# A change to a kernel

A Trainium2 kernel in Tile. Each change is traced through the code before it is run; then its result is given, and at the end why.

## The inputs

From the reference program:

~~~python
D_MODEL = 1024
BATCH = 1
SEQ = 2048
DEPTH = 2
GRID_W = 64
CTX_LEN = 256
N_MIXERS = 3
NORM_EPS = 1e-6
A_WIDTH = 2 * D_MODEL
A_CHUNK = 128
A_GROUPS = 8
B_WIDTH = 2 * D_MODEL
B_WINDOWS = (2, 4, 8, 16)
B_GROUP_W = B_WIDTH // len(B_WINDOWS)
C_HEAD_DIM = 64
C_Q_HEADS = D_MODEL // C_HEAD_DIM
C_KV_HEADS = C_Q_HEADS // 4
C_GROUP = C_Q_HEADS // C_KV_HEADS
C_QW = C_Q_HEADS * C_HEAD_DIM
C_KVW = C_KV_HEADS * C_HEAD_DIM
C_WINDOW = 128
C_BLOCK = 128
ROPE_THETA = 10000.0
kernel_name = 'hybrid_gmlp_pool_swa_prefix_dit'
_first_inputs = setup_inputs
_narrow_inputs = setup_inputs
~~~

The reference program's inputs, by name, type and shape:

~~~text
x: float32 [1, 2048, 1024]
c: float32 [1, 1024]
ctx: float32 [1, 256, 1024]
c_ctx: float32 [1024]
ada_w: float32 [2, 1024, 3072]
ada_b: float32 [2, 3072]
norm_g: float32 [2, 1024]
final_g: float32 [1024]
gmlp_w_in: float32 [1, 1024, 6144]
gmlp_vnorm_g: float32 [1, 2048]
gmlp_vnorm_b: float32 [1, 2048]
gmlp_w_s: float32 [1, 8, 128, 128]
gmlp_b_s: float32 [1, 8, 128]
gmlp_w_out: float32 [1, 2048, 1024]
pool_w_in: float32 [1, 1024, 4096]
pool_w_grp: float32 [1, 4, 512, 512]
pool_scale: float32 [1, 2048]
pool_w_out: float32 [1, 2048, 1024]
attn_w_in: float32 [0, 1024, 2560]
attn_sink: float32 [0, 16]
attn_w_out: float32 [0, 1024, 1024]
~~~

## The kernel

This version passes the check below. Parts that the changes do not touch are left out, as marked.

~~~python
from collections import deque
from contextlib import ExitStack
from functools import partial
import numpy as np
import concourse.bass as bass
import concourse.tile as tile
from concourse import mybir
from concourse.masks import make_identity
from concourse._compat import with_exitstack
F32 = mybir.dt.float32
F32R = mybir.dt.float32r
AF = mybir.ActivationFunctionType
ALU = mybir.AluOpType
P = 128
D = 1024
L = 2048
KD = D // P
NC = 16
TB = 512
W2 = 2 * TB
WIN = (2, 4, 8, 16)
# ... lines 22 to 28 stand in the diff
    def __init__(self):
        self.jobs, self.ready, self.loaded, self.made, self.ahead = [], {}, 0, 0, 3
    def add(self, *jobs):
        self.jobs.extend(jobs)
        return list(range(len(self.jobs) - len(jobs), len(self.jobs)))
    def make(self, n=1):
        for _ in range(n):
            while self.loaded < min(len(self.jobs), self.made + 1 + self.LEAD):
                load = self.jobs[self.loaded][0]
                if load is not None:
                    load()
                self.loaded += 1
            if self.made < len(self.jobs):
                self.ready[self.made] = self.jobs[self.made][1]()
                self.made += 1
    def get(self, i):
        self.make(max(0, i + self.ahead + 1 - self.made))
        return self.ready[i]
@with_exitstack
def hybrid_kernel(ctx: ExitStack, tc: tile.TileContext, a: dict):
    nc = tc.nc
# ... lines 50 to 56 stand in the diff
    wf_d = dram.tile([8, 2, P, 2, 4, P], F32, name="wf_d")
# ... lines 58 to 69 stand in the diff
    wk = None
    WK = {}
    def work(tag, width=512):
        return wk.tile([P, WK[tag][0]], F32, name=tag, tag=tag, bufs=WK[tag][1])[:, 0:width]
    def bank(name="ps"):
        return ps.tile([P, 512], F32, name=name, tag="ps")
# ... lines 76 to 85 stand in the diff
    side = deque()
    def do_side(n=1000):
        for _ in range(min(n, len(side))):
            side.popleft()()
    st = Stream()
    def st_load(dst, src):
        st.last = nc.sync.dma_start(dst, src).ins
    def load(dst, src):
        with tc.issue_after(st.last):
            nc.sync.dma_start(dst, src)
# ... lines 96 to 103 stand in the diff
        return p
    def half_jobs(src, step=W2):
        box = []
        def load():
            box.append(raw_tile())
            for o in range(0, W2, step):
                st_load(box[0][:, o:o + step], src()[:, o:o + step])
        return (load, lambda: split(box[0][:, 0:512])), (None, lambda: split(box[0][:, 512:W2]))
    def halves(src, step=W2):
        return st.add(*half_jobs(src, step))
    ORDER = (1, 2, 4, 6, 7, 5, 3)
    def unit_jobs(q):
        m = {}
        def load():
            r1, r2 = r = [raw_tile(), raw_tile()]
            for kh in range(2):
                st_load(r[kh], q(kh))
            m["b"] = r1[:, 0:512], r1[:, 512:W2], r2[:, 0:512], r2[:, 512:W2]
# ... lines 122 to 125 left out
        def j4():
            b11, b12, b21, b22 = m["b"]
            nc.vector.tensor_sub(b11, b12, b11)
            m["t2"] = work("t2")
            nc.vector.tensor_sub(m["t2"], b22, b11)
            nc.vector.tensor_sub(b21, b21, m["t2"])
            return split(b21)
        def j7():
            b11, b12, b21, b22 = m["b"]
# ... lines 135 to 138 left out
    def unit_jobs_made(m, c, q):
        src = ((q, 0, 0), (q, 1, 0), (t_d, 1, 0), (t_d, 1, 1), (t_d, 0, 1), (t_d, 0, 0), (q, 1, 1))
        jobs, box = [], []
        for i, (t, kh, nh) in enumerate(src):
            o = (i % 2) * 512
            def load(i=i, o=o, t=t, kh=kh, nh=nh):
                if i % 2 == 0:
                    box.append(raw_tile())
                src = t_d[m, c, kh] if t is t_d else q(kh)
                st_load(box[-1][:, o:o + 512], src[:, nh * 512:nh * 512 + 512])
            jobs.append((load, lambda i=i, o=o: split(box[i // 2][:, o:o + 512])))
        return jobs
    def two_units(u, g, mixed):
        n = 3 if mixed else len(ORDER)
        i = st.add(*u[:n], *g[:n], *u[n:], *g[n:])
        m = len(ORDER) + n
        return dict(zip(ORDER, i[:n] + i[2 * n:m])), dict(zip(ORDER, i[n:2 * n] + i[m:]))
    def wf(c, kh):
        return wf_d[c, kh].rearrange("p h k n -> p (h k n)")
    def half_job(src):
        box = []
        def load():
            box.append(raw_tile()[:, 0:512])
            st_load(box[0], src())
        return st.add((load, lambda: split(box[0])))[0]
    def fusion_jobs(g):
        rhs, lhs = [], [[], []]
        for kh in range(2):
            for cc in range(4):
                if kh == 0 and cc % 2 == 0:
# ... lines 169 to 178 stand in the diff
        def load():
            box.append(work("s"))
            st_load(box[0], y_d[c, :, b * TB:(b + 1) * TB])
        return load, lambda: split(box[0])
    def c_jobs(y, w):
        jobs = []
        for c in range(0, NC, 2):
            h = [half_jobs(lambda c=c: w[c]) for c in (c, c + 1)]
            i = st.add(y(c), h[0][0], y(c + 1), h[1][0], h[0][1], h[1][1])
            jobs.append(((i[0], i[2]), (i[1], i[3]), (i[4], i[5])))
        return jobs
    def c0_jobs(b):
        return c_jobs(lambda c: y0_job(c, b), a["g_wo"])
    def y1_job(c, t0, n, pair):
        box = []
        def load():
            for src in (mx_d, gs_d):
                box.append(work("g", n))
                st_load(box[-1], src[c, :, t0:t0 + n])
        def make():
            mx, gs = box
            nc.vector.scalar_tensor_tensor(mx, mx, psc[:, c:c + 1], gs, ALU.mult, ALU.mult)
            p = pair()
            put(p, mx)
            return p
# ... lines 204 to 206 left out
    def c2_jobs(t0, n):
        held = []
        def y(c):
            def pair():
# ... lines 211 to 213 left out
                return part(held[c // 4], every, slice((c % 4) * 512, (c % 4) * 512 + n))
            return st.add(y1_job(c, t0, n, pair))
# ... lines 216 to 218 left out
        for c in range(NC):
            ys += y(c)
            ws[0] += w(c, 0)
        for c in range(NC):
# ... lines 223 to 235 stand in the diff
    FIRST = ((0, 508), (508, 508))
    jpg = [pg_jobs()]
    jc1 = [c1_jobs(*s) for s in FIRST]
# ... lines 239 to 246 stand in the diff
    nc.gpsimd.dma_start(smalls, a["smalls"])
    small, o = {}, 0
    for name, w in SMALL:
        small[name] = smalls[:, o:o + w]
        o += w
    c_sb, vg, vb, psc, fg = (small[n] for n in ("c", "vn_g", "vn_b", "pool_scale", "final_g"))
    ada_b = [small[f"ada_b{i}"] for i in range(2)]
    norm_g = [small[f"norm_g{i}"] for i in range(2)]
    ident = cst.tile([P, P], F32, name="ident")
# ... lines 256 to 262 stand in the diff
    warm = bank("warm")
    for i in range(10):
        nc.tensor.matmul(warm[:, 0:P], ones, ones, start=True, stop=True)
    th8 = cst.tile([P, KD], F32, name="th8")
    nc.scalar.activation(th8, c_sb, AF.Tanh, scale=0.5)
    cond = cst.tile([P, KD], F32, name="cond")
    nc.vector.scalar_tensor_tensor(cond, th8, 1.0, c_sb, ALU.add, ALU.mult)
# ... lines 270 to 272 left out
    def ahead(n, fetch, places=2):
        got = []
        def get(i):
            while len(got) < min(n, i + 1 + places):
                got.append(fetch(len(got)))
            return got[i]
        return get
    def ada_steps(i, g0, ng, raw, acc_tile):
        box = []
        cols = slice(g0 * P, (g0 + ng) * P)
        def fetch(k):
# ... lines 284 to 290 stand in the diff
            acc = box[0][:, 0:ng * P]
            r = row(k)
            if k == 0:
                nc.vector.tensor_scalar_mul(acc, r, cond[:, 0:1])
            else:
                nc.vector.scalar_tensor_tensor(acc, r, cond[:, k:k + 1], acc, ALU.mult, ALU.add)
        def last():
            acc = box[0]
# ... lines 299 to 306 left out
    def ada_late(i, *gs):
        return [f for g in gs for f in ada_steps(i, g, 4, lambda: work("x"), lambda: work("ra"))]
    def rsqrt(out, v, tmp):
        pw, cols = v.shape
        power = nc.gpsimd.tensor_tensor(out, v, nhalf[:pw, 0:cols], ALU.pow).ins
        nc.vector.tensor_mul(tmp, out, out)
        nc.vector.tensor_mul(tmp, tmp, v)
        nc.vector.tensor_scalar(tmp, tmp, -0.5, 1.5, ALU.mult, ALU.add)
        nc.vector.tensor_mul(out, out, tmp)
        return power
    class Rms:
# ... lines 318 to 362 left out
        def steps(self, row):
            def step(d):
                self.square(row(d), d == 0)
            return [partial(step, d) for d in range(KD)] + [self.root, self.diagonals, self.spread]
    def src0(b):
        return lambda d: a["xT"][d, :, b * TB:(b + 1) * TB]
    def src1(b):
        return lambda d: x1_d[d, :, b * TB:(b + 1) * TB]
    def fetched_rms(src, n, acc, sq, wait=0):
        rms = Rms(n, acc, sq)
        def fetch(d):
# ... lines 374 to 380 stand in the diff
                rms.square(x, True)
            else:
                nc.scalar.activation(x, x, AF.Square)
                nc.vector.tensor_add(rms.acc, rms.acc, x)
# ... lines 385 to 398 stand in the diff
            x = tile_of()
            load(x, self.src[half](d))
            return x
        def modulate(self, half, d, x):
            i = self.i
            nc.vector.tensor_mul(x, x, self.rms[half].out)
            nc.scalar.activation(x, x, AF.Identity, bias=mod[i][:, d:d + 1], scale=acol[i][:, d:d + 1])
        def half_steps(self, half, rows=None):
            row = rows.__getitem__ if rows is not None else ahead(KD, lambda d: self.fetch(half, d, lambda: work("g")))
            def step(d):
                x = row(d)
# ... lines 410 to 428 stand in the diff
                    self.modulate(j // 2, (j % 2) * 4 + k, x)
# ... lines 430 to 437 stand in the diff
            def two(k):
                h11, h12, h21, s = xs[k]
                nc.vector.tensor_sub(s, s, h11)
                put(self.quarter("S2", k), s)
                nc.vector.tensor_sub(h21, h11, h21)
                put(self.quarter("S3", k), h21)
            def three(k):
                h11, h12, h21, s = xs[k]
# ... lines 446 to 475 stand in the diff
    def unit(rows, idx, dest, done):
        o11, o12, o21, o22 = dest
        held = []
        def step(pn, pace=1):
            w = st.get(idx[pn])
            x = rows.operand(NAME[pn])
            b = bank("pu")
# ... lines 483 to 497 left out
            elif pn == 5:
                nc.vector.tensor_add(o22, o22, b)
                nc.vector.tensor_add(o12, o12, b)
                done(3)
            else:
                nc.vector.tensor_add(o12, o12, b)
                done(1)
# ... lines 505 to 529 stand in the diff
            for kh in range(2):
                for o in (0, 512):
                    box.append(work("g"))
                    load(box[-1], q(kh)[:, o:o + 512])
        def sums():
            b11, b12, b21, b22 = box
            nc.vector.tensor_sub(b11, b12, b11)
            nc.vector.tensor_sub(b12, b22, b12)
            nc.vector.tensor_sub(b22, b22, b11)
            nc.vector.tensor_sub(b21, b21, b22)
            for j in range(4):
                nc.gpsimd.dma_start(t_d[m, c, j // 2, :, (j % 2) * 512:(j % 2) * 512 + 512], box[j])
        return [fetch, sums]
# ... lines 543 to 579 stand in the diff
                nc.tensor.matmul(pw, ones, wsT[:, q * 512:q * 512 + 512], start=True, stop=True)
                for g in range(4 * q, 4 * q + 4):
                    for c in (2 * g, 2 * g + 1):
# ... lines 583 to 670 stand in the diff
        if d % 2 == 0 or not turns:
            nc.vector.scalar_tensor_tensor(x, po, g, x, ALU.mult, ALU.add)
        else:
            t = work("th", x.shape[1])
            nc.scalar.activation(t, po, AF.Copy, scale=g)
            nc.vector.tensor_add(x, x, t)
    def c_phase(jobs, t0, n, x_src, gate, tag, store):
        st.ahead = 4
# ... lines 679 to 685 stand in the diff
        for c2, (iy, *iw) in enumerate(jobs):
            for d in range(KD):
                if c2 == 0:
                    po.append(bank("po"))
                for j in range(2):
                    w, y = st.get(iw[d // 4][j]), st.get(iy[j])
                    mm3(po[d][:, 0:n], part(w, every, slice((d % 4) * P, (d % 4 + 1) * P)), y,
                        c2 + j == 0, c2 + j == NC // 2)
                if d % 4 == 3:
                    do_side(pace)
            if c2 == NC // 2 - 2:
                row(0)
        for d in range(KD):
            x = row(d)
            residual(d, x, po[d][:, 0:n], gate)
            nc.gpsimd.dma_start(store[d, :, t0:t0 + n], x)
    def c_phase0(b):
# ... lines 703 to 750 stand in the diff
    edge_l = cst.tile([P, 4, 8], F32, name="edge_l")
    edge_r = cst.tile([P, 4, 8], F32, name="edge_r")
    for i, w in enumerate(WIN):
# ... lines 754 to 757 left out
    def pool_steps(bb, c, pc):
        lo, no = (16, W2 - 8) if bb == 0 else (8, W2 + 8)
        gi = c // 4
        win = WIN[gi]
        box = [pc, 1, lo - win // 2 + 1, lo + no + win // 2 - 1]
        steps = []
        def add():
            cur, width, a0, a1 = box
            dst = work("sw", 1048)
            if width == 1:
                nc.vector.tensor_add(dst[:, a0:a1], cur[:, a0 - 1:a1 - 1], cur[:, a0:a1])
            else:
                hh = width // 2
                a0, a1 = a0 + hh, a1 - hh
                nc.vector.tensor_add(dst[:, a0:a1], cur[:, a0 - hh:a1 - hh], cur[:, a0 + hh:a1 + hh])
            box[:] = [dst, 2 * width, a0, a1]
        def last():
# ... lines 775 to 782 left out
            t0 = 0 if bb == 0 else W2 - 8
# ... lines 784 to 789 left out
    def b_phase1(bb, rows):
        st.ahead = 4
        for c in range(8):
# ... lines 793 to 800 left out
            def pooled(j):
                if j == 1 or j == 2:
                    i = j % 2
                    cc = c + 8 * i
# ... lines 805 to 811 left out
            def gate(j):
                cc, t0 = c + 8 * (j % 2), bb * W2 + (j // 2) * TB
                th = work("th")
# ... lines 815 to 826 left out
    for b in (2, 3):
        rms, steps = fetched_rms(src1(b), TB, "ra", "x", 8)
        rms1.append(rms)
        b_phase1_side += steps
    side.extend(b_phase1_side)
    b_phase1(0, rows)
    rows = Rows(1, [src1(2), src1(3)], rms1)
    wide = []
    def half_wide():
        if not wide:
# ... lines 837 to 843 stand in the diff
    c_phase(jc1[1], *FIRST[1], x1_d, mod[1], "g", x2_d)
    def final_steps(t0, n):
        src = lambda d: x2_d[d, :, t0:t0 + n]
        rms, steps = fetched_rms(src, n, "ra", "x", 5)
        def fetch(d):
            x = work("x", n)
            load(x, src(d))
            return x
        row = ahead(KD, fetch)
# ... lines 853 to 856 left out
    st.ahead = 4
    for j, (t0, n) in enumerate(LAST):
# ... lines 859 to 861 left out
        rms = Rms(n, "ra", "x")
        last = j == len(LAST) - 1
# ... lines 864 to 880 left out
        pause = [] if last else [lambda: None] * 3
        side.extend(pause + [rms.root] + pause + [rms.diagonals] + pause + [partial(rms.spread, last)]
                    + [partial(final_out, rms, xt[d], d, t0, n, engs[d % 2]) for d in range(KD)])
    do_side()
def _layouts(i):
    def cols(v):
        return v.reshape(-1, P).T
    w = i["gmlp_w_in"][0]
# ... lines 889 to 900 stand in the diff
        "pool_wpT": pw[:, 0:2048].T.reshape(4, 4, P, W2),
        "pool_grp": i["pool_w_grp"][0].reshape(4, 2, 2, P, 512).transpose(0, 1, 3, 2, 4).reshape(4, 2, P, W2),
        "p_wg": quarters(pw[:, 2048:4096]),
        "p_wo": i["pool_w_out"][0].reshape(NC, P, D),
# ... lines 905 to 929 left out
~~~

## The check

Each version is built for the chip and then run in the instruction-level simulator with its race detector on. The run must end, and the outputs must be finite and agree with the reference within bounds. A version can fail by a data race, a semaphore race, a deadlock, NaN or inf, wrong values, a read of memory that it has not written, or a refusal by the build. The simulator fills memory that was never written with NaN and refuses most reads of bytes that still belong to an earlier tile. Tile gives a tile its slot at its first write; tiles of one tag take their slots in the order in which the code first writes them, while other ready work may be reordered; a deadlock over slots is found when the kernel is built.

## Change 1, to the kernel above

~~~diff
--- before.py
+++ after.py
@@ -22,7 +22,7 @@
 EPS = 1e-6
 SMALL = (("c", KD), ("ada_b0", 24), ("ada_b1", 24), ("norm_g0", KD), ("norm_g1", KD),
          ("vn_g", NC), ("vn_b", NC), ("pool_scale", NC), ("final_g", KD))
-NPAIR = 10
+NPAIR = 9
 LAST = ((W2 - 8, 388), (W2 + 380, 388), (W2 + 768, 256))
 class Stream:
     LEAD = 4
@@ -50,7 +50,6 @@
     cst = ctx.enter_context(tc.tile_pool(name="cst", bufs=1))
     big = ctx.enter_context(tc.tile_pool(name="big", bufs=1))
     pair_pool = ctx.enter_context(tc.tile_pool(name="pair", bufs=NPAIR))
-    raw_pool = ctx.enter_context(tc.tile_pool(name="raw", bufs=4))
     sp = ctx.enter_context(tc.tile_pool(name="sp", bufs=2))
     ps = ctx.enter_context(tc.tile_pool(name="ps", bufs=8, space=bass.MemoryType.PSUM))
     dram = ctx.enter_context(tc.tile_pool(name="dram", bufs=1, space=bass.MemoryType.DRAM))
@@ -58,12 +57,11 @@
     t_d = dram.tile([2, 8, 2, P, W2], F32, name="t_d")
     x1_d = dram.tile([KD, P, L], F32, name="x1_d")
     x2_d = dram.tile([KD, P, W2], F32, name="x2_d")
-    s_d = dram.tile([NC, P, L], F32, name="s_d")
+    v_d = dram.tile([2, 8, P, 8, 2 * P], F32, name="v_d")
     y_d = dram.tile([NC, P, L], F32, name="y_d")
     mx_d = dram.tile([NC, P, L], F32, name="mx_d")
     gs_d = dram.tile([NC, P, L], F32, name="gs_d")
-    hs_d = dram.tile([4, 4, P, TB], F32, name="hs_d")
-    bt_d = dram.tile([P, L], F32, name="bt_d")
+    bt_d = dram.tile([8, P, 2 * P], F32, name="bt_d")
     BIG = {"A": 6, "V": 4, "Q": 2, "X": 2}
     def bigtile(tag, dtype=F32R, name="big"):
         return big.tile([P, W2 * 2], dtype, name=name, tag=tag, bufs=BIG[tag])
@@ -76,10 +74,10 @@
     def part(pair, *idx):
         return tuple(t[idx] for t in pair)
     every = slice(None)
-    def mm3(out, w, x, first, last):
-        nc.tensor.matmul(out, w[0], x[0], start=first, stop=False)
-        nc.tensor.matmul(out, w[0], x[1], start=False, stop=False)
-        nc.tensor.matmul(out, w[1], x[0], start=False, stop=last)
+    def mm3(out, w, x, first, last, onto=False):
+        nc.tensor.matmul(out, w[0], x[0], start=first and not onto, stop=False, skip_group_check=onto)
+        nc.tensor.matmul(out, w[0], x[1], start=False, stop=False, skip_group_check=onto)
+        nc.tensor.matmul(out, w[1], x[0], start=False, stop=last, skip_group_check=onto)
     def put(pair, src):
         nc.scalar.copy(pair[0], src)
         nc.vector.tensor_sub(pair[1], src, pair[0].bitcast(F32))
@@ -96,8 +94,9 @@
     def new_pair():
         return (pair_pool.tile([P, 512], F32R, name="whi", tag="whi"),
                 pair_pool.tile([P, 512], F32R, name="wlo", tag="wlo"))
+    RAW = {}
     def raw_tile():
-        return raw_pool.tile([P, W2], F32, name="raw", tag="raw")
+        return RAW["pool"].tile([P, W2], F32, name="raw", tag="raw")
     def split(src):
         p = new_pair()
         put(p, src)
@@ -169,10 +168,51 @@
                     rhs += halves(lambda cc=cc: a["pool_grp"][g, cc // 2], 512 if g == 0 and cc == 0 else W2)
                 lhs[kh].append(half_job(lambda kh=kh, cc=cc: a["pool_wpT"][g, cc, :, kh * 512:kh * 512 + 512]))
         return rhs, lhs
+    VORDER = (1, 2, 6, 7, 5, 3, 4)
     def v_jobs():
-        return [[j for i in range(4) for j in halves(lambda n=n, i=i: a["g_wv"][n, i])] for n in range(4)]
+        out = []
+        for n in range(2):
+            row, low, last = [None] * 4, [None] * 4, [None] * 4
+            both = []
+            def first(k, n=n, row=row):
+                def load():
+                    r = raw_tile()
+                    st_load(r, a["g_wv"][n, k])
+                    row[k] = r[:, 0:512], r[:, 512:W2]
+                return load, lambda: split(row[k][0])
+            def second(k, n=n, low=low, both=both):
+                def load():
+                    if k % 2 == 0:
+                        both.append(raw_tile())
+                    low[k] = both[-1][:, (k % 2) * 512:(k % 2) * 512 + 512]
+                    st_load(low[k], a["g_wv"][n, k + 4, :, 0:512])
+                return load, lambda: split(low[k])
+            def sixth(k, n=n, row=row, low=low, last=last):
+                def load():
+                    last[k] = work("s")
+                    st_load(last[k], a["g_wv"][n, k + 4, :, 512:W2])
+                def make():
+                    b11, b12 = row[k]
+                    nc.vector.tensor_sub(b11, b12, b11)
+                    t2 = work("t2")
+                    nc.vector.tensor_sub(t2, last[k], b11)
+                    nc.vector.tensor_sub(low[k], low[k], t2)
+                    return split(t2)
+                return load, make
+            def seventh(k, row=row, last=last):
+                def make():
+                    b12 = row[k][1]
+                    nc.vector.tensor_sub(b12, last[k], b12)
+                    return split(b12)
+                return None, make
+            made = {1: first, 2: second, 6: sixth, 7: seventh,
+                    5: lambda k, row=row: (None, lambda: split(row[k][0])),
+                    3: lambda k, last=last: (None, lambda: split(last[k])),
+                    4: lambda k, low=low: (None, lambda: split(low[k]))}
+            out.append({pn: st.add(*[made[pn](k) for k in range(4)]) for pn in VORDER})
+        return out
     def ug_jobs():
-        return [two_units(unit_jobs(lambda kh, c=c: a["g_wu"][c, kh]), unit_jobs(lambda kh, c=c: a["g_wg"][c, kh]), c == 0)
+        return [two_units(unit_jobs(lambda kh, c=c: a["g_wu"][c, kh]), unit_jobs(lambda kh, c=c: a["g_wg"][c, kh]), False)
                 for c in range(8)]
     def y0_job(c, b):
         box = []
@@ -223,13 +263,11 @@
             ws[1] += w(c, 1)
         return ys, ws
     jf = [fusion_jobs(g) for g in range(4)]
-    jv = [v_jobs() for _ in range(2)]
-    jug = [ug_jobs()]
-    jc0 = [c0_jobs(0)]
-    jv += [v_jobs() for _ in range(2)]
-    jc0.append(c0_jobs(1))
-    jug.append(ug_jobs())
-    jc0 += [c0_jobs(2), c0_jobs(3)]
+    jv, jug, jc0 = [], [], []
+    for b in (0, 2):
+        jv.append(v_jobs())
+        jug.append(ug_jobs())
+        jc0 += [c0_jobs(b), c0_jobs(b + 1)]
     def pg_jobs():
         return [two_units(unit_jobs_made(0, c, partial(wf, c)),
                           unit_jobs_made(1, c, lambda kh, c=c: a["p_wg"][c, kh]), False) for c in range(8)]
@@ -239,8 +277,9 @@
     jpg.append(pg_jobs())
     jc2 = [c2_jobs(*s) for s in LAST]
     l0_stack = ExitStack()
+    RAW["pool"] = l0_stack.enter_context(tc.tile_pool(name="raw0", bufs=6))
     wk = l0_stack.enter_context(tc.tile_pool(name="wk0", bufs=1))
-    WK.update(g=(512, 9), s=(512, 4), th=(512, 2), t2=(512, 2), ra=(512, 1), x=(512, 3))
+    WK.update(g=(512, 9), s=(512, 4), th=(512, 1), t2=(512, 2), ra=(512, 1), x=(512, 2), bw=(3 * P, 1))
     st.ahead = 4
     st.get(0)
     smalls = cst.tile([P, sum(w for _, w in SMALL)], F32, name="smalls")
@@ -256,7 +295,7 @@
     make_identity(nc, ident)
     ones = cst.tile([P, P], F32, name="ones")
     nc.gpsimd.memset(ones, 1.0)
-    nhalf = cst.tile([P, 4], F32, name="nhalf")
+    nhalf = cst.tile([P, 8], F32, name="nhalf")
     nc.gpsimd.memset(nhalf, -0.5)
     for t in (vg, vb, psc):
         nc.gpsimd.tensor_scalar_mul(t, t, 0.5)
@@ -284,7 +323,7 @@
             r = raw()[:, 0:ng * P]
             load(r, a["ada_w"][i, k, :, cols])
             return r
-        row = ahead(KD, fetch)
+        row = ahead(KD, fetch, 1)
         def step(k):
             if k == 0:
                 box.append(acc_tile())
@@ -374,7 +413,7 @@
             x = work(sq, n)
             load(x, src(d))
             return x
-        row = ahead(KD, fetch)
+        row = ahead(KD, fetch, 1)
         def step(d):
             x = row(d)
             if d == 0:
@@ -385,14 +424,13 @@
         pause = [lambda: None] * wait
         return rms, ([partial(row, 0)] + [partial(step, d) for d in range(KD)] + pause
                      + [rms.root] + pause + [rms.diagonals] + pause + [rms.spread])
-    QN = {"A11": ("A", 0), "A12": ("A", 0), "A22": ("A", 0), "A21": ("Q", 0),
-          "S1": ("V", 0), "S3": ("V", 0), "S2": ("Q", 0), "S4": ("X", 0)}
+    QN = {"A11": "A", "A12": "A", "A22": "A", "S1": "V", "S3": "V", "S2": "Q", "S4": "X"}
     class Rows:
         def __init__(self, i, src, rms):
             self.i, self.src, self.rms, self.q = i, src, rms, {}
         def quarter(self, name, k):
             if name not in self.q:
-                tag = QN[name][0]
+                tag = QN[name]
                 self.q[name] = (bigtile(tag, name=name), bigtile(tag, name=name))
             return part(self.q[name], every, slice(k * 512, k * 512 + 512))
         def fetch(self, half, d, tile_of):
@@ -410,19 +448,11 @@
                 self.modulate(half, d, x)
                 put(self.quarter(f"A{half + 1}{d // 4 + 1}", d % 4), x)
             return [partial(row, 0)] + [partial(step, d) for d in range(KD)]
-        def sum_steps(self, tile_of, quarters=()):
+        def sum_steps(self, tile_of):
             xs = {}
             def fetch(k):
-                if quarters:
-                    xs[k] = [self.fetch(h, kh * 4 + k, tile_of) for h in range(2) for kh in range(2)]
+                xs[k] = [self.fetch(h, kh * 4 + k, tile_of) for h in range(2) for kh in range(2)]
             def mods(k):
-                if not quarters:
-                    xs[k] = []
-                    for name in ("A11", "A12", "A21", "A22"):
-                        hi, lo = self.quarter(name, k)
-                        xs[k].append(tile_of())
-                        nc.vector.tensor_add(xs[k][-1], hi.bitcast(F32), lo.bitcast(F32))
-                    return
                 if k < 3:
                     fetch(k + 1)
                 for j, x in enumerate(xs[k]):
@@ -430,8 +460,7 @@
             def one(k):
                 h11, h12, h21, h22 = xs[k]
                 for name, x in (("A11", h11), ("A12", h12), ("A22", h22)):
-                    if name in quarters:
-                        put(self.quarter(name, k), x)
+                    put(self.quarter(name, k), x)
                 s = h22
                 nc.vector.tensor_add(s, h21, h22)
                 put(self.quarter("S1", k), s)
@@ -446,30 +475,35 @@
                 nc.vector.tensor_sub(h12, h12, s)
                 put(self.quarter("S4", k), h12)
             return [partial(fetch, 0)] + [partial(f, k) for k in range(4) for f in (mods, one, two, three)]
-        def early_sums(self):
-            def make(k):
-                x = []
-                for name in ("A11", "A12", "A21", "A22"):
+        def rest_steps(self, rows):
+            xs = {}
+            def fetch(k):
+                xs[k] = [self.fetch(1, kh * 4 + k, lambda: work("g")) for kh in range(2)]
+            def one(k):
+                if k < 3:
+                    fetch(k + 1)
+                for kh, x in enumerate(xs[k]):
+                    self.modulate(1, kh * 4 + k, x)
+                put(self.quarter("A22", k), xs[k][1])
+            def two(k):
+                h21, s = xs[k]
+                nc.vector.tensor_add(s, h21, s)
+                put(self.quarter("S1", k), s)
+                nc.vector.tensor_sub(s, s, rows[k])
+                put(self.quarter("S2", k), s)
+            def three(k):
+                h21 = xs[k][0]
+                nc.vector.tensor_sub(h21, rows[k], h21)
+                put(self.quarter("S3", k), h21)
+            def four(k):
+                t, u = work("g"), work("g")
+                for x, name in ((t, "A12"), (u, "S2")):
                     hi, lo = self.quarter(name, k)
-                    x.append(work("g"))
-                    nc.vector.tensor_add(x[-1], hi.bitcast(F32), lo.bitcast(F32))
-                h11, h12, h21, h22 = x
-                nc.vector.tensor_add(h22, h21, h22)
-                nc.vector.tensor_sub(h21, h11, h21)
-                nc.vector.tensor_sub(h11, h22, h11)
-                nc.vector.tensor_sub(h12, h12, h11)
-                for j, t in enumerate((h11, h21, h22, h12)):
-                    nc.gpsimd.dma_start(hs_d[j, k], t)
-            names = [(name, j, k) for j, name in enumerate(("S2", "S3", "S1", "S4")) for k in range(4)]
-            def fetch(i):
-                x = work("x")
-                load(x, hs_d[names[i][1], names[i][2]])
-                return x
-            row = ahead(len(names), fetch)
-            def take(i):
-                x = row(i)
-                put(self.quarter(names[i][0], names[i][2]), x)
-            return [partial(make, k) for k in range(4)], [partial(row, 0)] + [partial(take, i) for i in range(len(names))]
+                    nc.vector.tensor_add(x, hi.bitcast(F32), lo.bitcast(F32))
+                nc.vector.tensor_sub(t, t, u)
+                put(self.quarter("S4", k), t)
+            return ([partial(fetch, 0)] + [partial(f, k) for k in range(4) for f in (one, two, three)],
+                    [partial(four, k) for k in range(4)])
         def operand(self, name):
             return [self.quarter(name, k) for k in range(4)]
     NAME = {1: "A11", 6: "S2", 2: "A12", 7: "S3", 4: "A22", 5: "S1", 3: "S4"}
@@ -505,25 +539,22 @@
             do_side(pace)
         return step
     def fuse(g):
-        rhs, lhs = jf[g]
-        stores = []
         for kh in range(2):
             pf = [bank("pf") for _ in range(4)]
             for cc in range(4):
-                x = st.get(rhs[cc])
-                w = st.get(lhs[kh][cc])
+                x = st.get(rhs_lhs(g)[0][cc])
+                w = st.get(rhs_lhs(g)[1][kh][cc])
                 for k in range(4):
                     mm3(pf[k], part(w, every, slice(k * P, (k + 1) * P)), x, cc == 0, cc == 3)
-                do_side(1 if g < 3 else 5)
-            t = bigtile("QAVV"[g], F32, "fst")
+                do_side(1 if g < 3 else 2)
             for kk in range(4):
-                dst = t[:, kk * 512:kk * 512 + 512]
-                nc.scalar.copy(dst, pf[kk])
-                stores.append(partial(
-                    nc.gpsimd.dma_start,
+                t = work("t2")
+                nc.scalar.copy(t, pf[kk])
+                nc.scalar.dma_start(
                     wf_d[(g % 2) * 4:(g % 2) * 4 + 4, kh, :, g // 2, kk, :].rearrange("j p n -> p j n"),
-                    dst.rearrange("p (j n) -> p j n", j=4)))
-        return stores
+                    t.rearrange("p (j n) -> p j n", j=4))
+    def rhs_lhs(g):
+        return jf[g]
     def sum_quarters(m, c, q):
         box = []
         def fetch():
@@ -543,37 +574,22 @@
     def paired(jobs):
         f = [g for t in jobs for g in t]
         return f[:1] + [g for i in range(1, len(f) - 1, 2) for g in (f[i + 1], f[i])] + f[-1:]
-    xb = []
+    xbig, xb = [], []
     def row_start(d):
         if d == len(xb):
-            xb.append(work("g"))
+            if d % 4 == 0:
+                xbig.append(bigtile("X", F32, "xb"))
+            xb.append(xbig[-1][:, (d % 4) * 512:(d % 4) * 512 + 512])
             load(xb[d], src0(0)(d))
         return xb[d]
-    rms0 = [Rms(TB, "ra", "x")]
-    ada = ada_steps(0, 0, 16, lambda: bigtile("V", F32, "araw"), lambda: bigtile("X", F32, "aacc"))
-    rs = rms0[0].steps(row_start)
-    rows = Rows(0, [src0(0), src0(1)], rms0)
-    rest = lambda: None
-    side.extend([ada[0], rs[0], rs[1], ada[1], rs[2], rest, ada[2], rs[3], rs[4], ada[3], rs[5], rest, ada[4], rs[6], rs[7], rest, ada[5],
-                 rest, ada[6], rs[8], rest, ada[7], rs[9], rest, ada[8], rs[10], ada[9]] + rows.half_steps(0, xb))
-    def late(f):
-        with tc.issue_after(rms0[0].pow):
-            f()
-    for g in range(4):
-        stores = fuse(g)
-        side.extend(partial(late, f) for f in stores)
-    do_side()
-    def spatial_steps(first):
+    def bias_steps():
         box = []
         def fetch():
-            box.extend((bigtile("X", F32, "bt"), bigtile("X", F32, "wsT")[:, 0:W2]))
+            box.extend((bigtile("V", F32, "bt"), raw_tile(), raw_tile()))
             load(box[1], a["w_sT"])
-            if not first:
-                load(box[0], bt_d)
+            load(box[2], a["b_s"].broadcast_to([P, 8 * P]))
         def make():
-            bt, wsT = box
-            bsb = raw_tile()
-            load(bsb, a["b_s"].broadcast_to([P, 8 * P]))
+            bt, wsT, bsb = box
             nc.gpsimd.tensor_scalar_mul(bsb, bsb, 0.5)
             for q in range(2):
                 pw = bank("pw")
@@ -583,88 +599,146 @@
                         nc.vector.scalar_tensor_tensor(
                             bt[:, c * P:(c + 1) * P], pw[:, (g % 4) * P:(g % 4 + 1) * P], vb[:, c:c + 1],
                             bsb[:, g * P:(g + 1) * P], ALU.mult, ALU.add)
-            nc.gpsimd.dma_start(bt_d, bt)
-        return box, [fetch, make] if first else [fetch]
-    def a_phase(b, rows, sgu):
-        st.ahead = 2
-        half = b % 2
-        h = rows.operand(f"A{half + 1}1") + rows.operand(f"A{half + 1}2")
-        v = [bigtile("V", F32, "v") for _ in range(4)]
-        bst = [sp.tile([P, 4, 6], F32, name="bst", tag="bst", bufs=4) for _ in range(4)]
-        pace = (len(side) + 13) // 14
-        for n in range(4):
-            for t in range(4):
-                pv = bank("pv")
-                for k in range(KD):
-                    w = st.get(jv[b][n][k])
-                    mm3(pv, part(h[k], every, slice(t * P, (t + 1) * P)), w, k == 0, k == KD - 1)
-                    if t == 3 and k < 6 and n < 3:
-                        st.make()
-                nc.scalar.activation(v[t][:, n * 512:(n + 1) * 512], pv, AF.Gelu_apprx_tanh)
-                nc.vector.bn_stats(bst[t][:, n, :], v[t][:, n * 512:(n + 1) * 512])
-                if n == 3:
-                    mv = sp.tile([P, 2], F32, name="mv", tag="mv", bufs=2)
-                    nc.vector.bn_aggr(mv, bst[t].rearrange("p a b -> p (a b)"))
-                    ve = sp.tile([P, 1], F32, name="ve", tag="ve", bufs=2)
-                    nc.vector.tensor_scalar_add(ve, mv[:, 1:2], EPS)
-                    rs = sp.tile([P, 1], F32, name="rs", tag="rs", bufs=2)
-                    rt = sp.tile([P, 1], F32, name="rt", tag="rt", bufs=2)
-                    rsqrt(rs, ve, rt)
-                    sh = sp.tile([P, 1], F32, name="sh", tag="sh", bufs=2)
-                    nc.vector.tensor_scalar(sh, mv[:, 0:1], rs, -1.0, ALU.mult, ALU.mult)
-                    nc.vector.tensor_scalar(v[t][:, 0:W2], v[t][:, 0:W2], mv[:, 0:1], rs, ALU.subtract, ALU.mult)
-                    nc.scalar.activation(v[t][:, W2:2 * W2], v[t][:, W2:2 * W2], AF.Identity, bias=sh, scale=rs)
-                do_side(pace)
-        do_side()
-        bt, wsT = sgu
-        for c0 in (0, 8):
-            pb = [bank("psp") for _ in range(8)]
-            for ts in ((0, 1, 2), (3,)):
-                for i, p in enumerate(pb):
-                    c = c0 + i
-                    for t in ts:
-                        nc.tensor.matmul(p[:, t * P:(t + 1) * P], v[t][:, c * P:(c + 1) * P],
-                                         wsT[:, (c // 2) * P:(c // 2 + 1) * P], start=True, stop=True)
-                    if ts[0] == 3:
-                        s = work("g")
-                        nc.vector.scalar_tensor_tensor(
-                            s.rearrange("p (t m) -> p t m", t=4), p.rearrange("p (t m) -> p t m", t=4), vg[:, c:c + 1],
-                            bt[:, c * P:(c + 1) * P].rearrange("p (o m) -> p o m", o=1).broadcast_to([P, 4, P]),
-                            ALU.mult, ALU.add)
-                        eng = nc.gpsimd if i % 2 else nc.scalar
-                        eng.dma_start(s_d[c, :, b * TB:(b + 1) * TB], s)
-    def b_phase0(bb, rows, pace):
+            nc.gpsimd.dma_start(bt_d.rearrange("g p n -> p g n"), bt.rearrange("p (g n) -> p g n", g=8))
+        return [fetch, make]
+    rms0 = [Rms(TB, "ra", "x")]
+    ada = ada_steps(0, 0, 16, lambda: bigtile("V", F32, "araw"), lambda: bigtile("V", F32, "aacc"))
+    rs = rms0[0].steps(row_start)
+    rows = Rows(0, [src0(0), src0(1)], rms0)
+    rest = lambda: None
+    rms, steps = fetched_rms(src0(1), TB, "ra", "x", 2)
+    rms0.append(rms)
+    side.extend([ada[0], rs[0], rs[1], ada[1], rs[2], rest, ada[2], rs[3], rs[4], ada[3], rs[5], rest, ada[4], rs[6], rs[7], rest, ada[5],
+                 rest, ada[6], rs[8], rest, ada[7], rs[9], rest, ada[8], rs[10], ada[9]])
+    halfs = rows.half_steps(0, xb)
+    two_ways = deque(steps)
+    for f in halfs:
+        side.append(f)
+        for _ in range(2):
+            if two_ways:
+                side.append(two_ways.popleft())
+    side.extend(two_ways)
+    late = rows.rest_steps(xb)
+    side.extend(bias_steps() + late[0])
+    for g in range(4):
+        fuse(g)
+    def v_phase(pb, rows):
+        st.ahead = 0
+        bst = sp.tile([P, 8, 4, 6], F32, name="bst", tag="bst", bufs=1)
+        def finish(i, n, t, src):
+            nc.scalar.activation(t, src, AF.Gelu_apprx_tanh)
+            nc.vector.bn_stats(bst[:, i, n, :], t)
+            nc.gpsimd.dma_start(v_d[pb, 2 * n:2 * n + 2, :, i, :].rearrange("c p n -> p c n"),
+                                t.rearrange("p (c n) -> p c n", c=2))
+        for n in range(2):
+            pa = [bank("pa") for _ in range(4)]
+            pv = {}
+            o = {}
+            for pn in VORDER:
+                idx, x = jv[pb][n][pn], rows.operand(NAME[pn])
+                for t in range(4):
+                    if pn in (1, 6, 7, 4):
+                        p, onto = pa[t], pn != 1
+                    else:
+                        onto = pn == 3
+                        if not onto:
+                            pv[t] = bank("pv")
+                        p = pv[t]
+                    for k in range(4):
+                        mm3(p, part(x[k], every, slice(t * P, (t + 1) * P)), st.get(idx[k]), k == 0, k == 3, onto)
+                    st.make()
+                    if pn in (1, 6, 5):
+                        o[t, pn] = work("g")
+                        nc.scalar.copy(o[t, pn], p)
+                    elif pn == 2:
+                        nc.vector.tensor_add(o[t, 1], o[t, 1], p)
+                        finish(t, 2 * n, o[t, 1], o[t, 1])
+                        if t == 3:
+                            pv = {}
+                    elif pn == 3:
+                        nc.vector.tensor_add(o[t, 6], o[t, 6], p)
+                        finish(t, 2 * n + 1, o[t, 6], o[t, 6])
+                    elif pn == 4:
+                        u = work("g")
+                        finish(4 + t, 2 * n, u, p)
+                    if pn == 5:
+                        nc.vector.tensor_add(o[t, 5], o[t, 5], pa[t])
+                        finish(4 + t, 2 * n + 1, o[t, 5], o[t, 5])
+                    do_side(1)
+        mv = sp.tile([P, 8, 2], F32, name="mv", tag="mv", bufs=1)
+        for i in range(8):
+            nc.vector.bn_aggr(mv[:, i, :], bst[:, i].rearrange("p a b -> p (a b)"))
+        ve, rs, rt, sh = (sp.tile([P, 8], F32, name=nm, tag=nm, bufs=1) for nm in ("ve", "rs", "rt", "sh"))
+        nc.vector.tensor_scalar_add(ve, mv[:, :, 1], EPS)
+        rsqrt(rs, ve, rt)
+        nc.vector.scalar_tensor_tensor(sh, mv[:, :, 0], -1.0, rs, ALU.mult, ALU.mult)
+        return mv, rs, sh
+    def spatial(pb, stats):
+        mv, rs, sh = stats
+        box = {}
+        def fetch(c):
+            bw = work("bw", 3 * P)
+            load(bw[:, 0:P], a["w_sT"][:, c * P:(c + 1) * P])
+            load(bw[:, P:3 * P], bt_d[c])
+            vt = []
+            for h in range(2):
+                vt.append(raw_tile())
+                load(vt[h], v_d[pb, c, :, 4 * h:4 * h + 4, :].rearrange("p t n -> p (t n)"))
+            box[c] = bw, vt
+        def normalise(c):
+            for i in range(8):
+                v = box[c][1][i // 4][:, (i % 4) * 2 * P:(i % 4 + 1) * 2 * P]
+                if i % 2:
+                    nc.scalar.activation(v, v, AF.Identity, bias=sh[:, i:i + 1], scale=rs[:, i:i + 1])
+                else:
+                    nc.vector.tensor_scalar(v, v, mv[:, i, 0:1], rs[:, i:i + 1], ALU.subtract, ALU.mult)
+        def mix(c):
+            bw, vt = box.pop(c)
+            out = {}
+            for h in range(2):
+                for j in range(2):
+                    p = bank("psp")
+                    for t in range(4):
+                        nc.tensor.matmul(p[:, t * P:(t + 1) * P], vt[h][:, t * 2 * P + j * P:t * 2 * P + (j + 1) * P],
+                                         bw[:, 0:P], start=True, stop=True)
+                    s = work("s")
+                    nc.vector.scalar_tensor_tensor(
+                        s.rearrange("p (t m) -> p t m", t=4), p.rearrange("p (t m) -> p t m", t=4),
+                        vg[:, 2 * c + j:2 * c + j + 1],
+                        bw[:, P + j * P:2 * P + j * P].rearrange("p (o m) -> p o m", o=1).broadcast_to([P, 4, P]),
+                        ALU.mult, ALU.add)
+                    out[2 * h + j] = s
+            return out
+        return fetch, normalise, mix
+    def b_phase0(bb, rows, stats):
         st.ahead = 4
-        pos = lambda c, j: (c + 8 * (j % 2), bb * W2 + (j // 2) * TB)
+        fetch, normalise, mix = spatial(bb, stats)
+        fetch(0)
+        normalise(0)
         for c in range(8):
             gu = [work("g") for _ in range(4)]
             u = unit(rows, jug[bb][c][0], gu, lambda j: nc.scalar.activation(gu[j], gu[j], AF.Gelu_apprx_tanh))
-            if c > 0:
-                for pn in ORDER:
-                    u(pn)
+            for i, pn in enumerate(ORDER):
+                u(pn)
+                if i == 3:
+                    ss = mix(c)
+            for j in (0, 2, 3, 1):
+                nc.vector.tensor_mul(ss[j], ss[j], gu[j])
             gt = [work("g") for _ in range(4)]
-            ss = {}
-            for j in (0, 2, 3, 1):
-                cc, t0 = pos(c, j)
-                ss[j] = work("s")
-                load(ss[j], s_d[cc, :, t0:t0 + TB])
             def gate(j):
-                cc, t0 = pos(c, j)
+                cc, t0 = 2 * c + j % 2, bb * W2 + (j // 2) * TB
                 s, th = ss[j], work("th")
                 nc.scalar.activation(th, gt[j], AF.Tanh, scale=0.5)
                 nc.vector.scalar_tensor_tensor(th, th, 1.0, gt[j], ALU.add, ALU.mult)
-                nc.vector.tensor_mul(s, s, gu[j])
                 nc.vector.tensor_mul(s, s, th)
                 nc.gpsimd.dma_start(y_d[cc, :, t0:t0 + TB], s)
             g = unit(rows, jug[bb][c][1], gt, gate)
-            if c > 0:
-                for pn in ORDER:
-                    g(pn)
-                continue
-            for pns, n in ((ORDER[:3], pace), (ORDER[3:], 1)):
-                for f in (u, g):
-                    for pn in pns:
-                        f(pn, n)
+            for i, pn in enumerate(ORDER):
+                g(pn)
+                if c < 7 and i == 0:
+                    fetch(c + 1)
+                if c < 7 and i == 3:
+                    normalise(c + 1)
         do_side()
     def residual(d, x, po, gate, turns=True):
         g = gate[:, 16 + d:17 + d]
@@ -679,7 +753,7 @@
         po = []
         pace = (len(side) + NC - 5) // (NC - 4)
         def fetch(d):
-            x = work("x" if d % 5 < 3 else tag, n)
+            x = work("x" if d % 4 < 2 else tag, n)
             load(x, x_src[d, :, t0:t0 + n])
             return x
         row = ahead(KD, fetch, 4)
@@ -703,48 +777,38 @@
         c_phase(jc0[b], b * TB, TB, a["xT"], mod[0], "s", x1_d)
     tsum = [sum_quarters(1, c, lambda kh, c=c: a["p_wg"][c, kh]) for c in range(8)]
     tsum += [sum_quarters(0, c, partial(wf, c)) for c in range(8)]
-    sgu, spatial = spatial_steps(True)
-    rms, steps = fetched_rms(src0(1), TB, "ra", "x", 3)
-    rms0.append(rms)
-    side.extend(spatial[:1] + steps + rows.half_steps(1) + spatial[1:])
-    do_side(2)
-    a_phase(0, rows, sgu)
-    early, sums = rows.early_sums()
-    side.extend(early + ada_late(0, 16, 20))
-    a_phase(1, rows, sgu)
+    side.extend(late[1])
+    stats = v_phase(0, rows)
+    do_side()
     rms0 = []
     for b in (2, 3):
         rms, steps = fetched_rms(src0(b), TB, "ra", "x", 5)
         rms0.append(rms)
         side.extend(steps)
-    side.extend(ada_late(1, 0, 4, 8))
-    side.extendleft(reversed(sums))
-    b_phase0(0, rows, 3)
+    side.extend(ada_late(0, 16, 20) + ada_late(1, 0, 4, 8))
+    b_phase0(0, rows, stats)
     rows = Rows(0, [src0(2), src0(3)], rms0)
-    side.extend(rows.half_steps(0) + paired(tsum[0:3]))
+    side.extend(paired(tsum[0:6]))
     c_phase0(0)
-    sgu, spatial = spatial_steps(False)
-    side.extend(spatial + rows.half_steps(1) + paired(tsum[3:6]))
-    do_side(2)
-    a_phase(2, rows, sgu)
-    side.extend(paired(tsum[6:10]))
-    a_phase(3, rows, sgu)
-    side.extend(rows.sum_steps(lambda: work("g")) + paired(tsum[10:12]))
+    side.extend(rows.sum_steps(lambda: work("g")))
     c_phase0(1)
+    do_side()
+    stats = v_phase(1, rows)
     rms1 = []
     for b in (0, 1):
         rms, steps = fetched_rms(src1(b), TB, "ra", "x", 8)
         rms1.append(rms)
         side.extend(steps)
     side.extend(ada_late(1, 12, 16, 20))
-    b_phase0(1, rows, 1)
-    side.extend(paired(tsum[12:16]))
+    b_phase0(1, rows, stats)
+    side.extend(paired(tsum[6:16]))
     c_phase0(2)
     rows = Rows(1, [src1(0), src1(1)], rms1)
-    side.extend(rows.sum_steps(lambda: work("g"), ("A11", "A12", "A22")))
+    side.extend(rows.sum_steps(lambda: work("g")))
     c_phase0(3)
     do_side()
     l0_stack.close()
+    RAW["pool"] = ctx.enter_context(tc.tile_pool(name="raw1", bufs=4))
     wk = ctx.enter_context(tc.tile_pool(name="wk1", bufs=1))
     WK.update(pc=(1048, 3), sw=(1048, 2), g=(512, 6), th=(512, 1), ra=(512, 1), x=(512, 3))
     keep = cst.tile([P, NC, 16], F32, name="keep")
@@ -837,7 +901,7 @@
             t = work("pc", 1048)
             wide.extend((t[:, 524:524 + 512], t[:, 0:512]))
         return wide.pop()
-    sums = rows.sum_steps(half_wide, ("A11", "A12", "A22"))
+    sums = rows.sum_steps(half_wide)
     side.extend(sums[:8])
     c_phase(jc1[0], *FIRST[0], x1_d, mod[1], "g", x2_d)
     side.extend(sums[8:])
@@ -889,12 +953,14 @@
     pw = i["pool_w_in"][0]
     def quarters(m):
         return m.reshape(2, 4, P, 2, 8, P).transpose(4, 0, 2, 3, 1, 5).reshape(8, 2, P, W2)
+    def neighbours(m):
+        return m.reshape(2, 4, P, 8, 2, P).transpose(3, 0, 2, 4, 1, 5).reshape(8, 2, P, W2)
     r = {
         "xT": i["x"][0].T.reshape(KD, P, L),
         "ada_w": i["ada_w"].reshape(2, KD, P, 3 * D),
-        "g_wu": quarters(w[:, 0:2048]),
-        "g_wv": w[:, 2048:4096].reshape(4, 2, P, 4, 512).transpose(3, 0, 2, 1, 4).reshape(4, 4, P, W2),
-        "g_wg": quarters(w[:, 4096:6144]),
+        "g_wu": neighbours(w[:, 0:2048]),
+        "g_wv": w[:, 2048:4096].reshape(8, P, 2, W2).transpose(2, 0, 1, 3),
+        "g_wg": neighbours(w[:, 4096:6144]),
         "g_wo": i["gmlp_w_out"][0].reshape(NC, P, D),
         "w_sT": i["gmlp_w_s"][0].transpose(2, 0, 1).reshape(P, 8 * P),
         "b_s": i["gmlp_b_s"][0].reshape(1, 8 * P),
~~~

### Trace

**1. Diff, in order.**
- `NPAIR` 10→9; `raw_pool` removed, now `RAW["pool"]` (raw0 with bufs=6, later raw1 with 4).
- `s_d` and `hs_d` go; `v_d` arrives; `bt_d` is reshaped.
- `mm3` gains `onto`: no start, and `skip_group_check`.
- `v_jobs` becomes seven-product jobs that use raw, `s` and `t2`; `jv` and `jug` are per pair of blocks.
- wk0: `th` 1, `x` 2, `bw` added; `nhalf` 8 wide; `ahead` places 1.
- `sum_steps` always writes A11, A12, A22; `early_sums` becomes `rest_steps` (A22, S1, S2, S3, then S4 and `four`).
- `fuse` stages in `t2` and stores from the ScalarE queue; its last group calls `do_side(2)` in place of 5. The `do_side()` after the fuse loop is gone.
- `spatial_steps`/`a_phase` become `bias_steps`, `v_phase`, `spatial`; `b_phase0` mixes per chunk.
- `c_phase` fetch uses `d % 4 < 2`; the main order is rewritten; the host layouts follow.

**2. Algebra of `v_phase`.** Job 6 gives t2 = b22-(b12-b11); job 7 gives b22-b12; job 4 is b21-t2, the negated T4. Bank `pa` collects 1, 6, 7, 4, which is P1+P6+P7-P4 = C21. `o[t,1]` gets P1 and then P2, which is C11. `o[t,6]` copies P1+P6 and adds bank `pv` of 5 and 3, which is C12. `o[t,5]` is P5 plus `pa` after 7, which is C22. The formulas close.

**3. PSUM accumulation.** `start=first and not onto` opens `pa` only at pn 1 and `pv` at pn 2 and 5. Each group has a bank of its own, and the Trainium skill's PSUM page states that a matmul without first_mm adds where the bit is set. pn 1 set all 512 columns, and the copies between do not touch the bits. Four `pa` plus four `pv` is eight banks, and the pn 2 banks are read out before pn 5 opens its own. That closes.

**4. Pairs with nine slots.** In `fuse` the jobs are r0, r1, l00, l01, r2, r3, l02, l03, l10..l13, that is 0..11. At cc=2, `get(6)` with ahead 4 makes job 10: live are r0..r3, l02, l03, l10, l11, l12 = 9. At cc=3 `get(7)` makes job 11 after l02's last matmul: 9 again. At kh=1, `get(8)` makes job 12: r0..r3, l10..l13 and one more = 9. In `v_phase`, four in use and four made ahead make 8. In `c_phase`, two y, two w and four ahead make 8. This fits.

**5. Raw slots.** Four `first` rows are held to pn 5's split, two `low` tiles to pn 4's: six in all. Job 28 (next n, row 0) loads when job 24 is made, after jobs 16–19. Job 32 loads at job 28, after 24–27. Within one pair the six suffice.

**6. Side queue against `v_phase`.** Question: are the rows' operands written before the new `v_phase` reads them, now that `do_side()` after the fuse loop is gone?
- First list: 17 + 10 = 27 entries, from `ada[0]` to `ada[9]`.
- `halfs`: `[partial(row, 0)]` plus 8 steps = 9.
- `steps` of `fetched_rms(..., 2)`: 1 + 8 + 2 + 1 + 2 + 1 + 2 + 1 = 18.
- The loop appends one half step and then two of `two_ways`: 27 entries, numbers 28–54. Half step h0 is 28, h1 (d=0) 31, h2 34, h3 37, h4 (d=3) 40, h5 (d=4) 43, h6 46, h7 49, h8 (d=7) 52.
- `bias_steps` are 55 and 56; `late[0]` is 57–69; `late[1]`, appended before `v_phase(0, rows)`, is 70–73.

`do_side(1 if g < 3 else 2)` runs inside the cc loop: 3·8·1 + 8·2 = 40 entries. Entry 40 is step(3), so A11 k=0..3 is just complete for pn 1.

**7. pn 2, n=0.** `do_side(1)` comes at the end of each t. During pn 1, entries 41–44 run: two `two_ways`, h5, one `two_ways`. Then pn 2 takes `rows.operand("A12")` and at t=0 loops `for k in range(4)` over `part(x[k], ...)`. `put(self.quarter(f"A{half + 1}{d // 4 + 1}", d % 4), x)` has written only d=4, so k=0. The k=1, 2, 3 thirds come from entries 46, 49 and 52. Entry 45 runs after t=0's matmuls, so those read three column blocks of A12 that nothing wrote.

Can Tile move the writes in front? Dependencies are tracked from the traced order: a write traced after a read is a write-after-read and stays behind it. No line drains the queue between: after the fuse loop stand only definitions, `tsum`, `side.extend(late[1])` and `stats = v_phase(0, rows)`. The omitted bodies (Rms, the end of `ada_steps`) belong to steps, whose number the explicit indices fix.

**8. pn 6, n=0.** After pn 2, 48 entries are done. `NAME[6]` is "S2". S2 is first written in `rest_steps`' `two(0)`: `late[0]` starts with fetch at 57, one(0) 58, two(0) 59; two(3) is 68. pn 6 spans entries 49–52. `rows.operand("S2")` therefore calls `bigtile("Q")` itself, and matmuls read a tile with no earlier write at all, hence no slot given by a first write. pn 7's S3 (from 60), pn 5's S1 (from 59 on) and pn 3's S4 (70–73; 60 entries run before pn 3) are in the same state. This is far outside any miscount of one or two.

**9. Later pair.** `v_phase(1, rows)` is preceded by `c_phase0(1)` and `do_side()`, so `sum_steps` is drained and all seven operands exist. Only the first call is affected.

**10. Remaining places.** `bst` [P,8,4,6]: `finish` fills i 0..7 and n 0..3, so it is complete. `bt_d` "g p n" matches [8,P,256] with a [P,2048] source. `bw` is loaded per c; `raw_tile` takes two per fetch and mix(c) reads them before fetch(c+1). `normalise` uses rs as a scale pointer from SBUF, which is legal. `rsqrt` with 8 columns fits `nhalf`. The `bias_steps` fetch (entry 55, pn 7, t=2) takes two raws after the makes of 16–18 freed rows 0–2. Nothing earlier in the run fails from these.

**11. Weighing.** The read of A12, and more plainly of S2, S3, S1 and S4 before any write in program order, is certain on every schedule. If the read is not refused as such, the NaN fill of the fresh A and Q slots would carry into `pv`, `pa` and the statistics, so NaN is the neighbouring form. Since S2's tile has no write at all before the read, the forecast is a refused read of never-written memory.

Verdict before the run: it reads memory that it has not written, or goes out of bounds (chance of passing: 4 in 100).

### Result

The version read memory that it had not written, or went out of bounds.

~~~text
RuntimeError: Attempt to read data for sbuf tensor A12_1155 (id: 245) accessed memory that's uninitialized
~~~

## Trying a fix

Step 7 found this fault: `A12_1155`, id 245, is an SBUF tile of quarter A12, read by pn 2 before its side steps wrote it; step 8 adds S2. The repair drains `side` before `v_phase(0, rows)` and keeps `bias_steps` off the raw slots already taken.

~~~diff
--- before.py
+++ after.py
@@ -586,5 +586,6 @@
         box = []
         def fetch():
-            box.extend((bigtile("V", F32, "bt"), raw_tile(), raw_tile()))
+            wsb = bigtile("V", F32, "wsb")
+            box.extend((bigtile("V", F32, "bt"), wsb[:, 0:W2], wsb[:, W2:2 * W2]))
             load(box[1], a["w_sT"])
             load(box[2], a["b_s"].broadcast_to([P, 8 * P]))
@@ -779,4 +780,5 @@
     tsum += [sum_quarters(0, c, partial(wf, c)) for c in range(8)]
     side.extend(late[1])
+    do_side()
     stats = v_phase(0, rows)
     do_side()
~~~

All seven operands are now written before `v_phase`. At the drain the stream holds all six raw slots, four rows and two `low`, so raw tiles in `bias_steps` would deadlock; one V tile carries both tables. `bt` and `wsb` take two of four V slots and are released for S1 and S3. S4 follows the last use of `xb`. Faults hidden later, in left-out lines or the spatial mixing, remain the main risk. Chance of passing: 77 in 100.

The patched version passed the check.

The run confirms that the patched version no longer has the refused read; the drain puts the writes first, and the V tile only keeps `bias_steps` off the raw slots. The patched version was not run on a chip. It cures the fault and moves more in the trace than was needed: all 33 remaining entries now stand before `v_phase`, though S4 is first read at pn 3. The forecast's raw-slot deadlock was not tried. "before its side steps wrote it" is too wide: k=0 was written. `v_phase(1, rows)` already had its drain.

## Why change 1 failed

The rule comes from the code and the message: a matmul traced ahead of the side entry that writes its operand reads whatever the tile holds, and Tile keeps that later write behind the read. Before the change, the `do_side(5)` calls inside `fuse(3)` ran all of `rows.half_steps(0, xb)`, so the A11 and A12 that `a_phase(0, rows, sgu)` reads were written. The queue was then filled again, but with `rows.half_steps(1)`, whose A21 and A22 are first read by `a_phase(1, rows, sgu)`, after the `do_side()` inside the first `a_phase`. A chip would be harmed (not run): the matmuls would take whatever bytes stood there.

The trace in hindsight. Step 7 decided it, on the count in step 6, and both hold. The result settles the doubt in step 11 whether the read would be refused or appear as NaN. Step 8's further reads of `S2`, `S3`, `S1` and `S4` were not reached in the failing run. Step 8 leaves out `A22`: pn 4 starts to read it after entry 64, and its k=3 is written by entry 67. The patched version has none of these early reads, since all 73 entries run before pn 1. Step 7's remark on the left-out ends of `Rms` and `ada_steps` rests on unseen lines, but the printed indices fix the count.

To carry over. When operands are produced by entries of a paced queue, and a drain before their consumer is removed or the consumer comes to read more of them, number the entries and compare each producer's number with how many have run before its first reader.
